# Input-norm row broadcast through DRAM, unpadded value tiles, an ordering hint on the attention-norm reciprocals, and a split last output accumulator

A Trainium2 kernel in Tile, reviewed for correctness before it was run.

## The reference

~~~python
import jax, jax.numpy as jnp
from jax import lax
import numpy as np
D_MODEL = 2048
BATCH = 1
SEQ = 512
DEPTH = 1
N_HEADS = 8
N_KV_HEADS = 2
HEAD_DIM = 128
ATTN_WIDTH = N_HEADS * HEAD_DIM
KV_WIDTH = N_KV_HEADS * HEAD_DIM
Q_BLOCK = 128
ROPE_THETA = 10000.0
ROPE_PAIRS = HEAD_DIM // 4
GRID_W = 64
LRU_WIDTH = D_MODEL // 2
LRU_BLOCKS = 8
LRU_BW = LRU_WIDTH // LRU_BLOCKS
LRU_C = 8.0
CONV_W = 4
CONV_PAD = (2, 1)
MIX_WIDTH = ATTN_WIDTH + LRU_WIDTH
IN_WIDTH = ATTN_WIDTH + 2 * KV_WIDTH + ATTN_WIDTH + 2 * LRU_WIDTH
SPLITS = (ATTN_WIDTH,
          ATTN_WIDTH + KV_WIDTH,
          ATTN_WIDTH + 2 * KV_WIDTH,
          2 * ATTN_WIDTH + 2 * KV_WIDTH,
          2 * ATTN_WIDTH + 2 * KV_WIDTH + LRU_WIDTH)
EPS = 1e-6
kernel_name = "hymba_griffin_axialrope_hybrid_block"
def rms_norm(x, w):
    xf = x.astype(jnp.float32)
    y = xf * lax.rsqrt(jnp.mean(xf * xf, axis=-1, keepdims=True) + EPS)
    return (y * w.astype(jnp.float32)).astype(x.dtype)
def axial_rope_tables(seq_len):
    rows = seq_len // GRID_W
    row = jnp.repeat(jnp.arange(rows, dtype=jnp.float32), GRID_W)
    col = jnp.tile(jnp.arange(GRID_W, dtype=jnp.float32), rows)
    inv_freq = ROPE_THETA ** (-jnp.arange(ROPE_PAIRS, dtype=jnp.float32) / ROPE_PAIRS)
    ang_r = row[:, None] * inv_freq[None, :]
    ang_c = col[:, None] * inv_freq[None, :]
    return jnp.cos(ang_r), jnp.sin(ang_r), jnp.cos(ang_c), jnp.sin(ang_c)
def rope_half(x, cos, sin):
    c = cos[None, :, None, :]
    s = sin[None, :, None, :]
    x1, x2 = jnp.split(x, 2, axis=-1)
    return jnp.concatenate([x1 * c - x2 * s, x2 * c + x1 * s], axis=-1)
def apply_axial_rope(x, tables):
    cr, sr, cc, sc = tables
    xf = x.astype(jnp.float32)
    x_row, x_col = jnp.split(xf, 2, axis=-1)
    out = jnp.concatenate([rope_half(x_row, cr, sr), rope_half(x_col, cc, sc)], axis=-1)
    return out.astype(x.dtype)
def attention_group(q, k, v, q_norm_w, k_norm_w):
    B, S, _ = q.shape
    G = N_HEADS // N_KV_HEADS
    tables = axial_rope_tables(S)
    q = rms_norm(q.reshape(B, S, N_HEADS, HEAD_DIM), q_norm_w)
    k = rms_norm(k.reshape(B, S, N_KV_HEADS, HEAD_DIM), k_norm_w)
    q = apply_axial_rope(q, tables)
    k = apply_axial_rope(k, tables)
    v = v.reshape(B, S, N_KV_HEADS, HEAD_DIM)
    scale = HEAD_DIM ** -0.5
    nb = S // Q_BLOCK
    q_blocks = q.reshape(B, nb, Q_BLOCK, N_KV_HEADS, G, HEAD_DIM).transpose(1, 0, 3, 4, 2, 5)
    k_t = k.transpose(0, 2, 1, 3)
    v_t = v.transpose(0, 2, 1, 3)
    def block(qb):
        s = jnp.einsum('bkgqd,bksd->bkgqs', qb.astype(jnp.float32), k_t.astype(jnp.float32)) * scale
        p = jax.nn.softmax(s, axis=-1)
        return jnp.einsum('bkgqs,bksd->bkgqd', p, v_t.astype(jnp.float32)).astype(q.dtype)
    out = lax.map(block, q_blocks)
    return out.transpose(1, 0, 4, 2, 3, 5).reshape(B, S, ATTN_WIDTH)
def block_diag(x, w):
    B, S, _ = x.shape
    xb = x.reshape(B, S, LRU_BLOCKS, LRU_BW)
    return jnp.einsum('bsnc,ncd->bsnd', xb, w).reshape(B, S, LRU_WIDTH)
def linear_scan(a, b, reverse):
    def op(c1, c2):
        a1, b1 = c1
        a2, b2 = c2
        return a1 * a2, a2 * b1 + b2
    _, h = lax.associative_scan(op, (a, b), axis=1, reverse=reverse)
    return h
def rg_lru_direction(xf, wa, ba, wx, bx, lam, reverse):
    r = jax.nn.sigmoid(block_diag(xf, wa) + ba)
    i = jax.nn.sigmoid(block_diag(xf, wx) + bx)
    log_a = -LRU_C * r * jax.nn.softplus(-lam)
    a = jnp.exp(log_a)
    mult = jnp.sqrt(-jnp.expm1(2.0 * log_a))
    return linear_scan(a, mult * (i * xf), reverse)
def lru_group(xr, conv_w, conv_b, lru_wa, lru_ba, lru_wx, lru_bx, lru_lambda):
    xc = lax.conv_general_dilated(xr, conv_w.astype(xr.dtype), window_strides=(1,),
                                  padding=[CONV_PAD],
                                  dimension_numbers=('NWC', 'WIO', 'NWC'),
                                  feature_group_count=LRU_WIDTH) + conv_b
    xf = xc.astype(jnp.float32)
    h_fwd = rg_lru_direction(xf, lru_wa[0].astype(jnp.float32), lru_ba[0].astype(jnp.float32),
                             lru_wx[0].astype(jnp.float32), lru_bx[0].astype(jnp.float32),
                             lru_lambda[0].astype(jnp.float32), reverse=False)
    h_bwd = rg_lru_direction(xf, lru_wa[1].astype(jnp.float32), lru_ba[1].astype(jnp.float32),
                             lru_wx[1].astype(jnp.float32), lru_bx[1].astype(jnp.float32),
                             lru_lambda[1].astype(jnp.float32), reverse=True)
    return (h_fwd + h_bwd).astype(xr.dtype)
def setup_inputs(seed: int = 0) -> dict:
    key = jax.random.key(seed)
    ks = jax.random.split(key, 16)
    f32 = jnp.float32
    x = jax.random.normal(ks[0], (BATCH, SEQ, D_MODEL), f32)
    norm_w = 1.0 + 0.02 * jax.random.normal(ks[1], (D_MODEL,), f32)
    w_in = jax.random.normal(ks[2], (D_MODEL, IN_WIDTH), f32) * D_MODEL ** -0.5
    q_norm_w = 1.0 + 0.02 * jax.random.normal(ks[3], (HEAD_DIM,), f32)
    k_norm_w = 1.0 + 0.02 * jax.random.normal(ks[4], (HEAD_DIM,), f32)
    conv_w = jax.random.normal(ks[5], (CONV_W, 1, LRU_WIDTH), f32) * CONV_W ** -0.5
    conv_b = 0.01 * jax.random.normal(ks[6], (LRU_WIDTH,), f32)
    lru_wa = jax.random.normal(ks[7], (2, LRU_BLOCKS, LRU_BW, LRU_BW), f32) * LRU_BW ** -0.5
    lru_ba = 0.01 * jax.random.normal(ks[8], (2, LRU_WIDTH), f32)
    lru_wx = jax.random.normal(ks[9], (2, LRU_BLOCKS, LRU_BW, LRU_BW), f32) * LRU_BW ** -0.5
    lru_bx = 0.01 * jax.random.normal(ks[10], (2, LRU_WIDTH), f32)
    u = jax.random.uniform(ks[11], (2, LRU_WIDTH), f32, minval=0.9, maxval=0.999)
    a0 = u ** (1.0 / LRU_C)
    lru_lambda = jnp.log(a0) - jnp.log1p(-a0)
    attn_norm_w = 1.0 + 0.02 * jax.random.normal(ks[12], (ATTN_WIDTH,), f32)
    lru_norm_w = 1.0 + 0.02 * jax.random.normal(ks[13], (LRU_WIDTH,), f32)
    w_out = jax.random.normal(ks[14], (MIX_WIDTH, D_MODEL), f32) * MIX_WIDTH ** -0.5
    return {"x": x, "norm_w": norm_w, "w_in": w_in, "q_norm_w": q_norm_w, "k_norm_w": k_norm_w,
            "conv_w": conv_w, "conv_b": conv_b, "lru_wa": lru_wa, "lru_ba": lru_ba,
            "lru_wx": lru_wx, "lru_bx": lru_bx, "lru_lambda": lru_lambda,
            "attn_norm_w": attn_norm_w, "lru_norm_w": lru_norm_w, "w_out": w_out}
def hybrid_layer(x, norm_w, w_in, q_norm_w, k_norm_w, conv_w, conv_b, lru_wa, lru_ba, lru_wx,
                 lru_bx, lru_lambda, attn_norm_w, lru_norm_w, w_out):
    h = rms_norm(x, norm_w)
    proj = jnp.einsum('bsd,de->bse', h, w_in)
    q, k, v, g_attn, xr, g_lru = jnp.split(proj, SPLITS, axis=-1)
    attn_out = attention_group(q, k, v, q_norm_w, k_norm_w)
    lru_out = lru_group(xr, conv_w, conv_b, lru_wa, lru_ba, lru_wx, lru_bx, lru_lambda)
    mixed = jnp.concatenate([rms_norm(attn_out, attn_norm_w) * jax.nn.silu(g_attn),
                             rms_norm(lru_out, lru_norm_w) * jax.nn.silu(g_lru)], axis=-1)
    return x + jnp.einsum('bse,ed->bsd', mixed, w_out)
def reference(x, norm_w, w_in, q_norm_w, k_norm_w, conv_w, conv_b, lru_wa, lru_ba, lru_wx,
              lru_bx, lru_lambda, attn_norm_w, lru_norm_w, w_out):
    for _ in range(DEPTH):
        x = hybrid_layer(x, norm_w, w_in, q_norm_w, k_norm_w, conv_w, conv_b, lru_wa, lru_ba,
                         lru_wx, lru_bx, lru_lambda, attn_norm_w, lru_norm_w, w_out)
    return x
_drawn_inputs = setup_inputs
def setup_inputs(seed=0):
    import zlib
    import numpy as np
    out = dict(_drawn_inputs(seed))
    spreads = {}
    factors = {'norm_w': 3.044,
     'q_norm_w': 7.885,
     'k_norm_w': 7.817,
     'lru_ba': 54.462,
     'lru_bx': 42.226,
     'attn_norm_w': 31.492,
     'lru_norm_w': 29.702,
     'conv_b': 3.218}
    for name, (base, spread) in spreads.items():
        noise = np.random.default_rng([zlib.crc32(name.encode()), seed]).standard_normal(out[name].shape)
        drawn = base * np.exp(spread * noise) if base else spread * noise
        out[name] = __import__('jax').numpy.asarray(drawn.astype(out[name].dtype))
    for name, factor in factors.items():
        out[name] = (out[name] * factor).astype(out[name].dtype)
    return out
~~~

## The kernel before

This version passed the check below.

Parts that the change does not touch are left out, as marked.

~~~python
import itertools
from contextlib import ExitStack
import numpy as np
import concourse.bass as bass
import concourse.tile as tile
from concourse import mybir
from concourse._compat import with_exitstack
from concourse.masks import make_identity
F32 = mybir.dt.float32
F32R = mybir.dt.float32r
AF = mybir.ActivationFunctionType
ALU = mybir.AluOpType
AX = mybir.AxisListType
P = 128
SEQ = 512
DM = 2048
KT = DM // P
NT = SEQ // P
HD = 128
NH = 8
NKV = 2
G = NH // NKV
NB = 8
EPS = 1e-6
GRID_W = 64
ROPE_PAIRS = HD // 4
ROPE_THETA = 10000.0
LRU_K2, LRU_B4 = 12, 9
AHEAD = 600
SOON = 150
WARM, WARM2 = 12, 7
BEGIN, STEPS, LATE = 11, 2, 3
H = 256
B = 32
TURNED = 5
NQ = P // B
C_Q, C_K, C_GA, C_XR, C_GL = 0, 1024, 1536, 2560, 3584
R_CW, R_CB, R_BA, R_BX, R_LAM, R_AN, R_LN, R_END = 0, 32, 40, 56, 72, 88, 96, 104
# ... lines 39 to 59 left out
):
# ... lines 61 to 64 left out
    def opened(name, side):
        pools[name] = tc.alloc_tile_pool(name=name, bufs=1, side=side, reuse_waits="tile")
# ... lines 67 to 77 left out
    opened("pad", "right").tile([P, 8], F32, name="pad")
# ... lines 79 to 81 left out
    ps = ctx.enter_context(tc.tile_pool(name="ps", bufs=4, space=bass.MemoryType.PSUM))
    dram = ctx.enter_context(tc.tile_pool(name="dram", bufs=1, space=bass.MemoryType.DRAM))
# ... lines 84 to 87 left out
    def x2():
        return pools["xw"].tile([P, SEQ], F32R, tag="x2", bufs=32, name=nm("x2"))
    def k2(dt=F32, shape=(P, SEQ)):
        return pools["lru"].tile(list(shape), dt, tag="k2", bufs=LRU_K2, name=nm("k2"))
    def b4(dt=F32, shape=(P, 2, SEQ)):
        return pools["lru"].tile(list(shape), dt, tag="b4", bufs=LRU_B4, name=nm("b4"))
    def at(tag, bufs, shape, dt=F32):
        return pools["att"].tile([P, *shape], dt, tag=tag, bufs=bufs, name=nm(tag))
    def ev(dt=F32):
        for pool, n in (("lru", 4), ("qkv", 4), ("fin", 4)):
            if pool in pools:
                return pools[pool].tile([P, SEQ], dt, tag="ev", bufs=n, name=nm("ev"))
    def pj():
        return ps.tile([P, SEQ], F32, tag="pj", name=nm("pj"))
    def mm():
        return ps.tile([P, SEQ], F32, tag="mm", name=nm("mm"))
    def const(shape, name, dt=F32):
        return cp.tile(list(shape), dt, tag=name, name=name)
    def f(ap):
        return ap.bitcast(F32)
    def mm3(acc, lh, ll, rh, rl, start, stop):
        nc.tensor.matmul(acc, lh, rh, start=start, stop=False)
        nc.tensor.matmul(acc, lh, rl, start=False, stop=False)
# ... lines 111 to 120 left out
    vec_st = const([R_END, P], "vec_st")
    def vec_load():
        for lo, src in (
            (R_CW, conv_w.rearrange("t o (n p) -> (t o n) p", p=P)),
# ... lines 125 to 133 left out
    vec = const([P, R_END], "vec")
    def columns(dst, src):
        n = src.shape[0]
        pt = mm()
# ... lines 138 to 143 left out
    def wraw(w, r0, c0, nk=1, queue=nc.sync):
        raw = wring.tile([P, 2, SEQ], F32, name=nm("wr"))
# ... lines 146 to 151 left out
    def wsplit(raw, k, copy=nc.scalar.copy):
        turn_of[0] += k
        pool = pools["wx" if "wx" in pools and turn_of[0] % 2 else "xw"]
        hi = pool.tile([P, SEQ], F32R, tag="wh", bufs=4, name=nm("wh"))
        lo = pool.tile([P, SEQ], F32R, tag="wl", bufs=4, name=nm("wl"))
# ... lines 157 to 169 left out
    def xload(c, nk=1):
        xc = b4(shape=(P, NT, 2 * P))
        for k in range(nk):
# ... lines 173 to 175 left out
            yield xc
    def behind(those):
        stack = ExitStack()
        for ins in those:
# ... lines 180 to 214 left out
    def put_aside(u, tag, bufs):
        aside_ = dram.tile([P, NQ, 2 * SEQ // NQ], F32, name=nm(tag), tag=tag, bufs=bufs)
        nc.sync.dma_start(aside_, u.rearrange("p b k t r -> p b (k t r)"))
        return aside_
    def bring_back(to, aside_):
        src = aside_.rearrange("(i c) b x -> b c i x", c=B)
        for b in range(NQ):
# ... lines 222 to 224 left out
    def in_order(v):
        return v.rearrange("p (t i r) -> p i t r", t=NT, i=NQ)
    def xchunk(c):
        with tc.high_priority(AHEAD):
            (xc,) = xload(c)
        yield
        if c < TURNED:
            with tc.high_priority(AHEAD):
                for k in range(2):
                    xturn(xc, 2 * c + k)
            if c == 2:
                yield
            with behind(split_done[2][1:] if c == 2 else ()):
                xsquare(xc, c)
            yield
            return
        u, back = (
            ring.tile([P, NQ, 2, NT, B], F32, name=nm("xu")) for ring in (aring, hring)
        )
        with tc.high_priority(AHEAD), tc.issue_after(squared[-1] if c == TURNED else split_done[3][1]):
            for t in range(NT):
                blocks(u, t, xc[:, t, :])
        yield
        with tc.high_priority(AHEAD):
            there = put_aside(u, "xd", KT // 2 - TURNED)
        with tc.issue_after(highs[TURNED - 1]):
            xsquare(xc, c)
        yield
        with tc.high_priority(AHEAD):
            bring_back(back, there)
        yield
        with tc.high_priority(AHEAD), behind(split_done[-1]):
            for k in range(2):
                kk = 2 * c + k
                xh[kk], xl[kk] = x2(), x2()
                hi, lo = (in_order(v) for v in (xh[kk], xl[kk]))
                v = back[:, :, k]
                nc.scalar.activation(v, v, AF.Identity, scale=nw[:, kk : kk + 1])
                x_parts[:] = nc.scalar.copy(hi, v).ins, nc.vector.tensor_sub(lo, v, f(hi)).ins
        yield
    last_pool = [None]
    def rsqrt_mean(dst, src, n, width):
        nc.gpsimd.tensor_scalar(dst, src, 1.0 / n, EPS, op0=ALU.mult, op1=ALU.add)
        last_pool[0] = nc.gpsimd.tensor_tensor(dst, dst, nhalf[:, :width], op=ALU.pow).ins
    rstd = const([P, NT], "rstd")
    rbc = const([P, SEQ], "rbc")
    def rows(dst, col, dg):
        shape = [P, NT, P]
        part = [const([P, NT], nm("part")) for _ in range(2)]
        parts = [dg() for _ in part]
        nc.vector.tensor_copy(part[0].bitcast(F32R), col)
        nc.vector.tensor_sub(part[1], col, part[0])
        for c, d in zip(part, parts):
            nc.vector.tensor_mul(
                d, ident[:, None, :].broadcast_to(shape), c[:, :, None].broadcast_to(shape)
            )
        yield
        pb = mm()
        for k, d in enumerate(parts):
            d = d.rearrange("p t q -> p (t q)")
            nc.tensor.matmul(pb, ones_r, d, start=k == 0, stop=k == 1)
        nc.vector.tensor_copy(dst, pb)
        yield
    def xstats():
        s = const([P, NT], "xsum")
        nc.vector.reduce_sum(s, ssq, axis=AX.X)
        rsqrt_mean(rstd, s, DM, NT)
        yield from rows(rbc, rstd, lambda: k2(F32R, (P, NT, P)))
    def proj_feat(c0, acc, first=None, given={}, take=None):
        acc += [pj() for _ in range(4)]
        for c in range(KT // 2):
            if c == 0 and first:
                for k, (wh, wl) in enumerate(first):
                    for j, (w, x_) in enumerate(((wh, xh), (wl, xh), (wh, xl))):
                        for e in range(4):
                            nc.tensor.matmul(
                                acc[e], w[:, e * P : (e + 1) * P], x_[k],
                                start=k == 0 and j == 0, stop=False,
                            )
                            if (j, e) in ((1, 1), (2, 3)):
# ... lines 305 to 308 left out
            if take:
                ws = take()
            else:
                ws = given[c] if c in given else wload(w_in, c * 2 * P, c0)
            for e in range(4):
                es = slice(e * P, (e + 1) * P)
                for k, (wh, wl) in enumerate(ws):
                    kk = 2 * c + k
                    mm3(acc[e], wh[:, es], wl[:, es], xh[kk], xl[kk], kk == 0, kk == KT - 1)
                yield c, e
    def tok_block(acc, w, r0, c0, lh, ll, nk):
        acc += [pj() for _ in range(NT)]
        for c in range(nk // 2):
            ws = wload(w, r0 + c * 2 * P, c0)
            for t in range(NT):
                ts_ = slice(t * P, (t + 1) * P)
                for k, (wh, wl) in enumerate(ws):
                    kk = 2 * c + k
                    mm3(acc[t], lh[kk][:, ts_], ll[kk][:, ts_], wh, wl, kk == 0, kk == nk - 1)
                yield c, t
    def proj_tok(c0, acc):
        yield from tok_block(acc, w_in, 0, c0, xh, xl, KT)
    def weave(fill, chain):
        for n in chain:
            for _ in range(n):
                next(fill, None)
    def drain(fill):
        for _ in fill:
            pass
    c1 = const([P, 2 * NB], "c1")
    c2 = const([P, 2 * NB], "c2")
    def lru_consts():
# ... lines 341 to 386 left out
    def lru_pair(n0, xrs, grs, steps, rest):
# ... lines 388 to 437 left out
        for b, n in enumerate((n0, n0 + 1)):
# ... lines 439 to 446 left out
            if b == 0:
                hp[n // 2] = hring.tile([P, 2, SEQ], F32, name=nm("hs"))
            nc.vector.tensor_add(hp[n // 2][:, b, :], i[:, 0, :], i[:, 1, :])
    def lru_squares():
        hsum = pools["rot"].tile([P, 2, SEQ], F32, tag="hsum", name="hsum")
        nc.scalar.activation(hsum, hp[0], AF.Square)
        for pair in hp[1:]:
            yield 2
            sq = pools["rot"].tile([P, 2, SEQ], F32, tag="hsq", bufs=1, name=nm("hsq"))
# ... lines 456 to 459 left out
    def rope_consts():
        rq, rk = (pools["rope"].tile([P, NT, 2, HD], F32, name=n, tag=n) for n in ("rq", "rk"))
# ... lines 462 to 474 left out
        return rq, rk
    def evac_tok(acc, tile_of):
        res = []
        with tc.high_priority():
# ... lines 479 to 483 left out
    def norm_rope(es, nh, tab):
        es = [e[:, : nh * HD].rearrange("p (h d) -> p h d", d=HD) for e in es]
        rs = []
        for e in es:
            r = pools["rot"].tile([P, nh], F32, tag=f"rr{nh}", bufs=NT, name=nm("rr"))
            for h in range(nh):
                sq = pools["rot"].tile([P, HD], F32, tag="sh", bufs=1, name=nm("sh"))
                nc.scalar.activation(sq, e[:, h, :], AF.Square, accum_out=r[:, h : h + 1])
            rsqrt_mean(r, r, HD, nh)
            rs.append(r)
        for t, (e, r) in enumerate(zip(es, rs)):
            sq = pools["rot"].tile([P, nh, HD], F32, tag="sq", bufs=2, name=nm("sq"))
            nc.vector.tensor_mul(e, e, r[:, :, None].broadcast_to([P, nh, HD]))
            for s in range(2):
                nc.vector.tensor_mul(
                    sq.rearrange("p h (a s d) -> p h a s d", s=2, d=32)[:, :, :, s, :],
                    e.rearrange("p h (a s d) -> p h a s d", s=2, d=32)[:, :, :, 1 - s, :],
                    tab[:, t, 1, :].rearrange("p (a s d) -> p a s d", s=2, d=32)[:, None, :, s, :]
                    .broadcast_to([P, nh, 2, 32]),
                )
            nc.vector.tensor_mul(e, e, tab[:, t, 0, :][:, None, :].broadcast_to([P, nh, HD]))
            nc.vector.tensor_add(e, e, sq)
        return es
    kth, ktl = [None] * NKV, [None] * NKV
    vh = [None] * NT
    vl = [None] * NT
    asides = []
    def sent(es, nh, *us):
        us = us or [
            pools["rot"].tile([P, NQ, 2, NT, B], F32, tag="uq", bufs=2, name=nm("uq"))
            for _ in range(nh // 2)
        ]
        for n, u in enumerate(us):
            for t, e in enumerate(es):
                blocks(u, t, e[:, 2 * n : 2 * n + 2].rearrange("p h d -> p (h d)"))
            yield
            asides.append(put_aside(u, "qd", 5))
    def landed(aside_):
        to = pools["qkv"].tile([P, NQ, 2, NT, B], F32, tag="lq", bufs=2, name=nm("lq"))
        bring_back(to, aside_)
        return to
    def split_head(pair, k, hi, lo):
        src = pair[:, :, k]
        hi, lo = (in_order(v) for v in (hi, lo))
        return nc.scalar.copy(hi, src).ins, nc.vector.tensor_sub(lo, src, f(hi)).ins
    def kv(es):
        turned_k = sent(norm_rope(es, NKV, rk), NKV)
        yield 20
        opened("wx", "right")
        for t in range(NT):
            vv = es[t][:, NKV * HD :]
            vt = aside(
                lambda *a: pools["qkv"].tile(*a, tag="v", bufs=NT, name=nm("v")), 2 * NKV * HD // H
            )
            vh[t], vl[t] = vt[:, 0, :], vt[:, 1, :]
            nc.scalar.copy(vh[t], vv)
            nc.vector.tensor_sub(vl[t], vv, f(vh[t]))
        yield from lru_squares()
        yield 2
        drain(turned_k)
        yield 6
        pair = landed(asides.pop(0))
        for h in range(NKV):
            yield (12, 4)[h]
            kt = pools["qkv"].tile([P, 2, SEQ], F32R, tag="kt", bufs=NKV, name=nm("kt"))
            kth[h], ktl[h] = kt[:, 0, :], kt[:, 1, :]
            those = split_head(pair, h, kth[h], ktl[h])
        parts = halved(
            sums["l"],
            lambda: pools["rope"].tile([P, SEQ], F32R, tag="kv", bufs=NT, name=nm("kv")),
            those,
        )
        yield 4
        spread(gbc, parts, NB * P)
    qs = {}
    def turned(h):
# ... lines 560 to 563 left out
    def weights(q, g, t, turned_, first=()):
        qh, ql = q
        tt = slice(t * P, (t + 1) * P)
        sc = mm()
        mm3(sc, qh[:, tt], ql[:, tt], kth[g], ktl[g], True, True)
        mx, sm = (at(n, 6, (1,)) for n in ("mx", "sm"))
        with ExitStack() as stack:
# ... lines 571 to 574 left out
            nc.scalar.activation(p, sc, AF.Exp, bias=mx, accum_out=sm)
        nc.vector.reciprocal(sm, sm)
        last_pool[0] = nc.gpsimd.tensor_scalar(p, p, sm, 0.0, op0=ALU.mult, op1=ALU.add).ins
        nc.vector.transpose(
            turned_[:, :, :, t % 2, :].rearrange("p a s c -> p s a c"),
            p.rearrange("p (s a c) -> p s a c", a=NQ, c=B),
        )
    def moved(turned_, half, his):
        aside_ = dram.tile([P, NQ, NT * H // NQ], F32, name=nm("pd"), tag="pd", bufs=2 * NH)
# ... lines 584 to 596 left out
    def values(h, hi, lo):
# ... lines 598 to 605 left out
        if h % 2 == 0:
            ap_[h // 2] = aring.tile([P, 2, SEQ], F32, name=nm("av"))
# ... lines 608 to 621 left out
    def attention():
# ... lines 623 to 628 left out
        for i in range(last + NT + LATE):
            h, t = divmod(i, NT)
            if i < last:
# ... lines 632 to 634 left out
                weights(qs[h], h // G, t, u, first)
                if t == 0 and 0 < h < NH - 1:
                    turned(h + 1)
                if t % 2:
                    units[i] = moved(u, t // 2, pts.setdefault(h, []))
            for j in (i - 1, i - 3):
                if j in units:
                    next(units[j])
            if i < 2:
                es = [e[:, 2 * i : 2 * i + 2] for e in rot]
                writes.append(sent(es, 2, at("u", 4, (NQ, 2, NT, B))))
                next(writes[i])
            elif i < 4:
                drain(writes[i - 2])
            if t == 2 and h % 2 and asides:
                next_pair()
            j = i - NT - LATE
            if j >= 0 and j % NT == NT - 1:
                hi, lo, *summed[:] = pts.pop(j // NT)
                values(j // NT, hi, lo)
            yield STEPS + (last <= i < last + NT)
    def gate(gs, pairs, row, sig):
        for e, g in enumerate(gs):
            if e == 0 or sig:
                ss = [sig()] if sig else gs
                with ExitStack() as stack:
                    for parts in pts.values():
                        if parts:
                            stack.enter_context(tc.issue_after(parts[-2]))
                    for s, src in zip(ss, [g] if sig else gs):
                        nc.scalar.activation(s, src, AF.Silu)
            s = ss[0] if sig else g
            yield 4
            dst = pairs[e // 2][:, e % 2, :]
            nc.vector.scalar_tensor_tensor(dst, dst, v1(row + e), s, op0=ALU.mult, op1=ALU.mult)
    def fin_s(shape=(P, SEQ), dt=F32):
        return pools["fin"].tile(list(shape), dt, tag="s", bufs=2, name=nm("s"))
    eps = const([P, 48], "eps")
    nc.gpsimd.memset(eps, EPS)
    def halved(src, tile_of, those=()):
        hi, lo = tile_of(), tile_of()
        with behind(those):
            nc.scalar.copy(hi, src)
            nc.vector.tensor_sub(lo, src, f(hi))
        return hi, lo
    def spread(dst, parts, n):
        pb = mm()
        for k, part in enumerate(parts):
            nc.tensor.matmul(pb, ones_r, part, start=k == 0, stop=k == 1)
        nc.scalar.activation(dst, pb, AF.Sqrt, scale=1.0 / n, bias=eps[:, :1])
        for t in range(NT):
            ts_ = slice(t * P, (t + 1) * P)
            nc.vector.reciprocal(dst[:, ts_], dst[:, ts_])
    gbc = const([P, SEQ], "gbc")
    def normed(pair):
        nc.vector.tensor_mul(pair, pair, gbc[:, None, :].broadcast_to([P, 2, SEQ]))
    P1, Q6, Q5, Q7, P2, Q3, Q4 = 0, 5, 4, 3, 2, 6, 1
    NP = DM // (2 * P)
    tokens = [slice(t * P, (t + 1) * P) for t in range(NT)]
    def seven(pair, hi, lo):
        src = pair.rearrange("p k (j e) -> p (k j) e", e=H)
        res = pools["fin"].tile([P, 4, H], F32, tag="t4", bufs=2, name=nm("t4"))
        a = nc.vector.tensor_sub
        a(res[:, 0:2], src[:, 0:1].broadcast_to([P, 2, H]), src[:, 1:3])
        a(res[:, 2], src[:, 1], res[:, 1])
        a(res[:, 3], src[:, 3], res[:, 2])
        for to, part in ((slice(0, 3), src[:, 1:4]), (slice(3, 7), res)):
            nc.scalar.copy(hi[:, to], part)
            nc.vector.tensor_sub(lo[:, to], part, f(hi[:, to]))
    def aside(tile_of, n):
        t = tile_of([P, n * H + 16], F32R)
        return t[:, 8 : 8 + n * H].rearrange("p (n e) -> p n e", e=H)
    def kept(pool, i):
        return [
            pools[pool].tile([P, 7, H], F32R, tag=f"{t}{i}", bufs=1, name=nm(t))
            for t in ("mh", "ml")
        ]
    split_of = [0]
    def split(*blocks):
        i = split_of[0] % 4
        split_of[0] += 1
        hi, lo = (
            pools["out" if i else "fin"].tile([P, 2, SEQ], F32R, tag=f"{t}{i}", bufs=1, name=nm(t))
            for t in ("wh", "wl")
        )
        n = 0
        for b in blocks:
            to = slice(n, n + b.shape[1])
            nc.scalar.copy(hi[:, to], b)
            nc.vector.tensor_sub(lo[:, to], b, f(hi[:, to]))
            n += b.shape[1]
        return hi, lo
    t1, t2, t4, t30, t31 = (
        dram.tile([NP, P, SEQ + 16], F32, name=t, tag=t)[:, :, :SEQ]
# ... lines 729 to 733 left out
    def copy_to(*pairs):
        with tc.issue_after(loads_done[nc.sync]):
            for dst, src in pairs:
                nc.sync.dma_start(dst, src)
    def add_to(dst, src):
        nc.gpsimd.dma_start(dst, src, accum_op=ALU.add)
    def first_sums():
        for m in range(NP + 1):
            if m < NP:
                copy_to(*((t3[g][m], block(m, 0, 2 * g)) for g in range(2)))
            if m:
                for g in range(2):
                    add_to(t3[g][m - 1], block(m - 1, 1, 2 * g))
            yield
        for m in range(NP):
            copy_to((t1[m], block(m, 0, 0)), (t2[m], t30[m]))
            yield
# ... lines 751 to 764 left out
    def in_wr(n=2):
        return wring.tile([P, n, SEQ], F32, name=nm("wr"))
    def in_av(n=2):
        return aring.tile([P, n, SEQ], F32, name=nm("wr"))
    def in_kept(tag):
        return lambda: pools["out"].tile([P, 2, SEQ], F32, tag=tag, bufs=1, name=nm("wr"))
    def in_fin(tag, bufs, n):
        return pools["fin"].tile([P, n, SEQ], F32, tag=tag, bufs=bufs, name=nm("wr"))
# ... lines 773 to 784 left out
    def feed1(g, i, got):
        m = mixed[i][0] // (2 * P)
        x_, y_ = next(places[g])(), next(places[g])()
        if g == 0:
            nc.sync.dma_start(x_[:, 0], t1[m])
            nc.sync.dma_start(x_[:, 1], block(m, 0, 1))
        else:
            nc.sync.dma_start(x_.rearrange("p j e -> p (j e)"), block(m, 0, 2 * g, 2))
        nc.sync.dma_start(y_[:, 0], t2[m] if g == 0 else block(m, 1, 2 * g))
        nc.sync.dma_start(y_[:, 1], t3[g][m])
        ys = [y_]
        if g:
# ... lines 797 to 805 left out
    def feed2(g, i, got):
        m = mixed[i][0] // (2 * P)
        x_ = in_wr()
        nc.sync.dma_start(x_.rearrange("p j e -> p (j e)"), block(m, 1, 2 * g, 2))
        if g == 0:
            z = in_av(1)
            nc.sync.dma_start(z[:, 0], t4[m])
        else:
            z = kept_t2.pop(i)
            nc.vector.tensor_add(z, z, x_[:, 1:2])
        yield
        got.append(split(x_))
        yield
        got.append(split(z))
        yield
    def outputs(work):
        order = [(g, n, i) for g in range(2) for n in range(2) for i in range(NP)]
        feeds, parts = [], []
        for g, n, i in order:
            parts.append([])
            feeds.append((feed1, feed2)[n](g, i, parts[-1]))
        def feed(u):
            if u < len(feeds):
                next(feeds[u])
        def product(dst, i, k, b, n):
            ah, al = (t[:, k] for t in mixed[i][1])
            bh, bl = (t[:, n] for t in b)
            for s in range(2):
                ts_ = slice(s * P, (s + 1) * P)
                for j, (lh, rh) in enumerate(((ah, bh), (ah, bl), (al, bh))):
                    nc.tensor.matmul(
                        dst[s], lh[:, ts_], rh, start=i == 0 and j == 0, stop=i == 7 and j == 2
                    )
        def banks(*kinds):
            return [[kind() for _ in range(2)] for kind in kinds]
        with tc.high_priority(SOON):
            for u in (0, 1, 0, 0, 1):
                feed(u)
        next(work)
        feed(1)
        next(work)
        feed(2)
        for g in range(2):
            xs = [
                pools["out"].tile([P, NT, SEQ], F32, tag=t, bufs=1, name=nm(t))
                for t in ("xt", "cb")
            ]
            def leave(t, j, queue, e0=0, e1=SEQ):
                c0 = (2 * g + j) * SEQ
                queue.dma_start(of[tokens[t], c0 + e0 : c0 + e1], xs[j][:, t, e0:e1])
            def last(t0, j, acc, cut=1):
                for s in range(2):
                    n = cut if s else 1
                    for e0 in range(0, SEQ, SEQ // n):
                        e1 = e0 + SEQ // n
                        to = xs[j][:, t0 + s, e0:e1]
                        nc.vector.tensor_add(to, to, acc[s][:, e0:e1])
                        queue = nc.scalar if e1 < SEQ else nc.sync
                        leave(t0 + s, j, queue if g else nc.gpsimd, e0, e1)
            p1, q5, q6, q7 = banks(*((mm, mm, pj, pj), (pj, mm, mm, pj))[g])
            for i in range(NP):
                u = 16 * g + i
                xb, yb = parts[u]
                product(p1, i, P1, xb, 1)
                if i < NP - 1:
                    product(q5, i, Q5, xb, 0)
                    next(work, None)
                    feed(u + 2)
                    product(q6, i, Q6, yb, 0)
                    product(q7, i, Q7, yb, 1)
                    feed(u + 2)
                    feed(u + 3)
                    continue
                for s in range(2):
                    nc.scalar.copy(xs[1][:, 2 + s], p1[s])
                product(q6, i, Q6, yb, 0)
                for s in range(2):
                    nc.vector.tensor_sub(xs[1][:, s], xs[1][:, 2 + s], q6[s])
                product(q5, i, Q5, xb, 0)
                for s in range(2):
                    nc.vector.tensor_sub(xs[0][:, 2 + s], q5[s], xs[1][:, s])
                feed(u + 2)
                product(q7, i, Q7, yb, 1)
                for s in range(2):
                    nc.vector.tensor_add(xs[0][:, s], q7[s], xs[0][:, 2 + s])
                feed(u + 2)
                for s in range(2):
                    nc.vector.tensor_sub(xs[1][:, s], xs[1][:, s], q7[s])
                feed(u + 3)
            def residual(m, j):
                xr = in_av() if g else in_fin("t4", 2, 2)
                c0 = (2 * g + j) * SEQ
                nc.gpsimd.dma_start(
                    xr,
                    xf[2 * m * P : 2 * (m + 1) * P, c0 : c0 + SEQ].rearrange("(t p) e -> p t e", p=P),
                )
                yield
                to = xs[j][:, 2 * m : 2 * m + 2]
                nc.vector.tensor_add(to, to, xr)
                if (m, j) == (0, 0):
                    for t in range(2):
                        leave(t, 0, nc.gpsimd)
                yield
            rs = [residual(n // 2, n % 2) for n in range(4)]
            next(rs[0]), next(rs[1])
            q3, p2, q4 = banks(*((mm, mm, pj), (pj, mm, mm))[g])
            takes = ((q3, Q3, 0, 0), (p2, P2, 0, 1), (q4, Q4, 1, 0))
            ends = ((2, 0), (2, 1), (0, 1))
            added = (2, 3, 4, 5) if g else (2, 3, 5, 6)
            for i in range(NP - 2 * g):
                u = 16 * g + NP + i
                for (dst, k, b, n), (t0, j) in zip(takes, ends):
                    product(dst, i, k, parts[u][b], n)
                    if i == NP - 1:
                        last(t0, j, dst)
                    if k == P2:
                        if i in added:
                            next(rs[added.index(i)])
                        if i in (2, 3):
                            next(rs[i])
                        feed(u + 2)
                feed(u + 2)
                feed(u + 3)
        for (dst, k, b, n), (t0, j) in zip(takes, ends):
            for i in (NP - 2, NP - 1):
                product(dst, i, k, parts[24 + i][b], n)
            last(t0, j, dst, 2 if k == Q4 else 1)
    ctx.enter_context(tc.manual_schedule(engines={mybir.EngineType.PE}))
    a1, a2, a3, a4, a5 = [], [], [], [], []
    warm, wv = mm(), ones.bitcast(mybir.dt.bfloat16)
    def busy(n):
        for _ in range(n):
            nc.tensor.matmul(warm[:, : 2 * P], wv[:, :P], wv, start=True, stop=True)
    opened("rope", "left")
    busy(WARM)
    s1 = ExitStack()
    s1.enter_context(tc.manual_schedule(engines={mybir.EngineType.SP}))
    s2 = ExitStack()
    s2.enter_context(
        tc.manual_schedule(engines={mybir.EngineType.Activation, mybir.EngineType.DVE})
    )
    given = {}
    with tc.high_priority():
        xs, ws = xload(0, 2), wraw(w_in, 0, C_XR, 2)
        nc.scalar.dma_start(nw_st, norm_w.rearrange("(k p) -> k p", p=P))
        xc, raw = next(xs), next(ws)
        next(xs), next(ws)
        table = const([P, 1], "table")
        nc.scalar.activation(table, ones[:, :1], AF.Exp)
        first = []
# ... lines 956 to 959 left out
        busy(WARM2)
    stats = xstats()
    chunks = [xchunk(c) for c in range(1, KT // 2)]
    raws = {}
    def fetch_x(c):
        with tc.high_priority(AHEAD):
            (raws[c],) = wraw(w_in, c * 2 * P, C_XR)
    def split_x(c):
        with tc.high_priority(AHEAD), behind(x_parts):
            given[c] = [wsplit(raws[c], k) for k in range(2)]
    moves = {
# ... lines 971 to 977 left out
    def move(step):
        for name in moves.get(step, "").split():
            n = int(name[1])
            if name[0] == "x":
                next(chunks[n - 1])
            else:
                (fetch_x if name[0] == "w" else split_x)(n)
    for step in proj_feat(C_XR, a1, first, given):
        if step is None:
            with tc.high_priority():
                first.append(wsplit(raw, 1))
                xturn(xc, 1)
            xsquare(xc, 0)
            move(None)
            given[1] = wload(w_in, 2 * P, C_XR)
            continue
        c, e = step
        move(step)
        if (c, e) == (1, 2):
            s2.close()
        if (c, e) == (4, 2):
            with tc.high_priority(AHEAD):
                vec_load()
        if (c, e) == (7, 1):
            columns(vec, vec_st)
        if (c, e) in ((4, 3), (KT // 2 - 1, 0)):
            with tc.high_priority(AHEAD), tc.issue_after(split_done[-1][1]):
                next(stats)
    s1.close()
    last_x = loads_done["lru"] = loads_done[nc.sync]
    lru_consts()
    fill = proj_feat(C_XR + SEQ, a2)
    wsums = itertools.chain(first_sums(), more_sums())
    def with_sums(fill, n, first=0, end=999):
        for k, _ in enumerate(fill):
            if first <= k < end and (k - first) % n == 0:
                next(wsums, None)
            yield
    fill = with_sums(fill, 8, 16)
    weave(fill, lru_half(0, a1))
# ... lines 1018 to 1020 left out
    def kv_proj():
        yield from proj_tok(C_K, a3)
        kvs.extend(
            evac_tok(
                a3, lambda: pools["rope"].tile([P, SEQ], F32, tag="kv", bufs=NT, name=nm("kv"))
# ... lines 1026 to 1029 left out
    opened("rot", "left")
    opened("qkv", "right")
    def q_proj(c0, acc):
        yield from proj_tok(c0, acc)
        rot[:] = norm_rope(evac_tok(acc, ev), G, rq)
    def both():
        yield from q_proj(C_Q, a4)
        drain(sent(rot, G))
        yield from q_proj(C_Q + SEQ, a5)
    fill = with_sums(both(), 3)
    weave(fill, kv(kvs))
    drain(fill)
    closed("rot", "rope", "wx")
    sums["a"] = const([P, SEQ], "asum")
    opened("att", "right")
    for shape, tag, bufs in (
        ([P, SEQ], "p", 3),
        ([P, 2, SEQ], "q", 2),
        ([P, NQ, NT, 2, B], "u", 4),
        ([P, NT, 2, NQ, H // NQ], "ph", 1),
        ([P, NT, 2, NQ, H // NQ], "pl", 1),
        ([P, NQ, NT, H // NQ], "pt", 2),
        ([P, 32], "pad", 1),
    ):
        pools["att"].tile(shape, F32, tag=tag, bufs=bufs, name=nm(tag))
# ... lines 1055 to 1065 left out
    def gates():
        todo = iter(())
        for n, (c0, row) in enumerate(((C_GL, R_LN), (C_GL + SEQ, R_LN + 4), (C_GA, R_AN))):
            acc, wait = [], 0
            for k, _ in enumerate(proj_feat(c0, acc, take=take)):
                if n == 0 and k >= 16 and k % 4 == 0:
                    normed(hp[k // 4 - 4])
                if wait == 0:
                    wait = next(todo, 99)
                wait -= 1
                yield
            evacs = evac_bc(acc, summed)
            if n < 2:
                todo = gate(evacs, hp[2 * n : 2 * n + 2], row, None)
            else:
                late.extend(evacs)
    for _ in range(3):
# ... lines 1083 to 1086 left out
    with tc.manual_schedule(engines={mybir.EngineType.SP}):
        weave(fill, attention())
    closed("att", "qkv")
    opened("fin", "right")
    for shape, tag, bufs in (
        [([P, 2, SEQ], t + "0", 1) for t in ("wh", "wl")]
        + [([P, SEQ], "s", 2), ([P, SEQ], "ev", 4)]
        + [([P, 7, H], f"{t}{i}", 1) for i in (3, 2, 1, 0) for t in ("mh", "ml")]
        + [([P, 4, H], "t4", 2)]
    ):
        pools["fin"].tile(shape, F32, tag=tag, bufs=bufs, name=nm(tag))
    mixed = [[(NH + 2 * q) * P, None] for q in range(4)] + [[2 * q * P, None] for q in range(4)]
    def build(i, pair, parts):
        mixed[i][1] = parts
        seven(pair, *parts)
    for q in range(4):
        build(q, hp[q], kept("fin", q))
    drain(fill)
    def later():
        with tc.high_priority():
            parts = halved(sums["a"], lambda: fin_s(dt=F32R))
        yield 2
        with tc.high_priority():
            spread(gbc, parts, NH * HD)
        yield 4
        for pair in ap_[:2]:
            normed(pair)
        yield 4
        todo = gate(late, ap_[:2], R_AN, fin_s)
        for _ in range(3):
            yield next(todo)
        build(4, ap_[0], [hring.tile([P, 7, H], F32R, name=nm(t)) for t in ("mh", "ml")])
        yield from todo
        for pair in ap_[2:]:
            normed(pair)
    acc = []
    wsums = last_sums()
    fill = with_sums(proj_feat(C_GA + SEQ, acc, take=take), 1, 8, 8 + 2 * NP)
    weave(fill, later())
    drain(fill)
    closed("xw")
    opened("out", "left")
    for shape, tag in (
        [([P, NT, SEQ], t) for t in ("xt", "cb")]
        + [([P, 7, H], f"{t}{i}") for i in (5, 7, 6) for t in ("ml", "mh")]
        + [([P, 2, SEQ], f"{t}{i}") for i in (3, 2, 1) for t in ("wl", "wh")]
    ):
        pools["out"].tile(shape, F32, tag=tag, bufs=1, name=nm(tag))
    def last_gates():
# ... lines 1136 to 1146 left out
        yield
    last = ExitStack()
    E = mybir.EngineType
    last.enter_context(tc.manual_schedule(engines={E.Activation, E.DVE, E.SP, E.Pool}))
    outputs(last_gates())
    last.close()
    closed("out", "wr", "cp")
    closed("fin", "hq", "pad")
# ... lines 1155 to 1164 left out
_INS = [
# ... lines 1166 to 1168 left out
def kernel(**inputs):
# ... lines 1170 to 1174 left out
    for name, a in given + [("rope", _rope_table())]:
        arrays[f"in_{name}_dram"] = a
        args.append(
            nc.dram_tensor(
# ... lines 1179 to 1181 left out
    args.append(nc.dram_tensor("out_0_dram", (1, SEQ, DM), F32, kind="ExternalOutput").ap())
# ... lines 1183 to 1187 left out
~~~

## The change

The change takes the broadcast of the input RMS factor off the tensor engine: the per-token column is turned with a 32x32 vector transpose, stored as one row in DRAM and read back into all partitions, and the vector-parameter load moves beside it. The value tiles lose their padding. The reciprocals of the attention norm are queued behind a recent weight split. At the end of the output projection the second half of `q4` is folded into the output early, so that only short half-width products in fresh banks remain before the last stores.

~~~diff
--- before.py
+++ after.py
@@ -267,30 +267,24 @@
         nc.gpsimd.tensor_scalar(dst, src, 1.0 / n, EPS, op0=ALU.mult, op1=ALU.add)
         last_pool[0] = nc.gpsimd.tensor_tensor(dst, dst, nhalf[:, :width], op=ALU.pow).ins
     rstd = const([P, NT], "rstd")
     rbc = const([P, SEQ], "rbc")
-    def rows(dst, col, dg):
-        shape = [P, NT, P]
-        part = [const([P, NT], nm("part")) for _ in range(2)]
-        parts = [dg() for _ in part]
-        nc.vector.tensor_copy(part[0].bitcast(F32R), col)
-        nc.vector.tensor_sub(part[1], col, part[0])
-        for c, d in zip(part, parts):
-            nc.vector.tensor_mul(
-                d, ident[:, None, :].broadcast_to(shape), c[:, :, None].broadcast_to(shape)
-            )
-        yield
-        pb = mm()
-        for k, d in enumerate(parts):
-            d = d.rearrange("p t q -> p (t q)")
-            nc.tensor.matmul(pb, ones_r, d, start=k == 0, stop=k == 1)
-        nc.vector.tensor_copy(dst, pb)
-        yield
     def xstats():
         s = const([P, NT], "xsum")
         nc.vector.reduce_sum(s, ssq, axis=AX.X)
         rsqrt_mean(rstd, s, DM, NT)
-        yield from rows(rbc, rstd, lambda: k2(F32R, (P, NT, P)))
+        across, along = k2(shape=(P, B)), k2(shape=(P, B))
+        nc.gpsimd.memset(across, 0.0)
+        nc.vector.tensor_copy(across[:, :NT], rstd)
+        nc.vector.transpose(along, across)
+        yield
+        row = dram.tile([1, SEQ], F32, name="rows", tag="rows")
+        to = row.rearrange("o (t b r) -> (o b) t r", b=NQ, r=B)
+        for b in range(NQ):
+            nc.sync.dma_start(to[b], along[b * B : b * B + NT])
+        yield
+        nc.sync.dma_start(rbc, row.broadcast_to([P, SEQ]))
+        yield
     def proj_feat(c0, acc, first=None, given={}, take=None):
         acc += [pj() for _ in range(4)]
         for c in range(KT // 2):
             if c == 0 and first:
@@ -531,11 +525,9 @@
         yield 20
         opened("wx", "right")
         for t in range(NT):
             vv = es[t][:, NKV * HD :]
-            vt = aside(
-                lambda *a: pools["qkv"].tile(*a, tag="v", bufs=NT, name=nm("v")), 2 * NKV * HD // H
-            )
+            vt = pools["qkv"].tile([P, 2, NKV * HD], F32R, tag="v", bufs=NT, name=nm("v"))
             vh[t], vl[t] = vt[:, 0, :], vt[:, 1, :]
             nc.scalar.copy(vh[t], vv)
             nc.vector.tensor_sub(vl[t], vv, f(vh[t]))
         yield from lru_squares()
@@ -676,16 +668,17 @@
         with behind(those):
             nc.scalar.copy(hi, src)
             nc.vector.tensor_sub(lo, src, f(hi))
         return hi, lo
-    def spread(dst, parts, n):
+    def spread(dst, parts, n, those=()):
         pb = mm()
         for k, part in enumerate(parts):
             nc.tensor.matmul(pb, ones_r, part, start=k == 0, stop=k == 1)
         nc.scalar.activation(dst, pb, AF.Sqrt, scale=1.0 / n, bias=eps[:, :1])
         for t in range(NT):
             ts_ = slice(t * P, (t + 1) * P)
-            nc.vector.reciprocal(dst[:, ts_], dst[:, ts_])
+            with behind(those):
+                nc.vector.reciprocal(dst[:, ts_], dst[:, ts_])
     gbc = const([P, SEQ], "gbc")
     def normed(pair):
         nc.vector.tensor_mul(pair, pair, gbc[:, None, :].broadcast_to([P, 2, SEQ]))
     P1, Q6, Q5, Q7, P2, Q3, Q4 = 0, 5, 4, 3, 2, 6, 1
@@ -700,11 +693,8 @@
         a(res[:, 3], src[:, 3], res[:, 2])
         for to, part in ((slice(0, 3), src[:, 1:4]), (slice(3, 7), res)):
             nc.scalar.copy(hi[:, to], part)
             nc.vector.tensor_sub(lo[:, to], part, f(hi[:, to]))
-    def aside(tile_of, n):
-        t = tile_of([P, n * H + 16], F32R)
-        return t[:, 8 : 8 + n * H].rearrange("p (n e) -> p n e", e=H)
     def kept(pool, i):
         return [
             pools[pool].tile([P, 7, H], F32R, tag=f"{t}{i}", bufs=1, name=nm(t))
             for t in ("mh", "ml")
@@ -826,16 +816,17 @@
             feeds.append((feed1, feed2)[n](g, i, parts[-1]))
         def feed(u):
             if u < len(feeds):
                 next(feeds[u])
-        def product(dst, i, k, b, n):
+        def product(dst, i, k, b, n, ss=range(2), es=slice(None), ends_=(0, NP - 1)):
             ah, al = (t[:, k] for t in mixed[i][1])
             bh, bl = (t[:, n] for t in b)
-            for s in range(2):
+            for s in ss:
                 ts_ = slice(s * P, (s + 1) * P)
                 for j, (lh, rh) in enumerate(((ah, bh), (ah, bl), (al, bh))):
                     nc.tensor.matmul(
-                        dst[s], lh[:, ts_], rh, start=i == 0 and j == 0, stop=i == 7 and j == 2
+                        dst[s][:, es], lh[:, ts_], rh[:, es],
+                        start=i == ends_[0] and j == 0, stop=i == ends_[1] and j == 2,
                     )
         def banks(*kinds):
             return [[kind() for _ in range(2)] for kind in kinds]
         with tc.high_priority(SOON):
@@ -852,17 +843,14 @@
             ]
             def leave(t, j, queue, e0=0, e1=SEQ):
                 c0 = (2 * g + j) * SEQ
                 queue.dma_start(of[tokens[t], c0 + e0 : c0 + e1], xs[j][:, t, e0:e1])
-            def last(t0, j, acc, cut=1):
-                for s in range(2):
-                    n = cut if s else 1
-                    for e0 in range(0, SEQ, SEQ // n):
-                        e1 = e0 + SEQ // n
-                        to = xs[j][:, t0 + s, e0:e1]
-                        nc.vector.tensor_add(to, to, acc[s][:, e0:e1])
-                        queue = nc.scalar if e1 < SEQ else nc.sync
-                        leave(t0 + s, j, queue if g else nc.gpsimd, e0, e1)
+            def last(t0, j, acc, ss=range(2), e0=0, e1=SEQ):
+                for s in ss:
+                    to = xs[j][:, t0 + s, e0:e1]
+                    nc.vector.tensor_add(to, to, acc[s][:, e0:e1])
+                    queue = nc.scalar if e1 < SEQ else nc.sync
+                    leave(t0 + s, j, queue if g else nc.gpsimd, e0, e1)
             p1, q5, q6, q7 = banks(*((mm, mm, pj, pj), (pj, mm, mm, pj))[g])
             for i in range(NP):
                 u = 16 * g + i
                 xb, yb = parts[u]
@@ -914,9 +902,14 @@
             added = (2, 3, 4, 5) if g else (2, 3, 5, 6)
             for i in range(NP - 2 * g):
                 u = 16 * g + NP + i
                 for (dst, k, b, n), (t0, j) in zip(takes, ends):
-                    product(dst, i, k, parts[u][b], n)
+                    if g and i == NP - 3 and k == Q4:
+                        product(dst, i, k, parts[u][b], n, (0,))
+                        product(dst, i, k, parts[u][b], n, (1,), ends_=(0, i))
+                        nc.vector.tensor_add(xs[j][:, t0 + 1], xs[j][:, t0 + 1], dst[1])
+                    else:
+                        product(dst, i, k, parts[u][b], n)
                     if i == NP - 1:
                         last(t0, j, dst)
                     if k == P2:
                         if i in added:
@@ -926,11 +919,17 @@
                         feed(u + 2)
                 feed(u + 2)
                 feed(u + 3)
         for (dst, k, b, n), (t0, j) in zip(takes, ends):
-            for i in (NP - 2, NP - 1):
-                product(dst, i, k, parts[24 + i][b], n)
-            last(t0, j, dst, 2 if k == Q4 else 1)
+            pieces = [(dst, (0, 1), 0, SEQ, (0, NP - 1))]
+            if k == Q4:
+                pieces = [(dst, (0,), 0, SEQ, (0, NP - 1))] + [
+                    ((None, pj()), (1,), e0, e0 + H, (NP - 2, NP - 1)) for e0 in (0, H)
+                ]
+            for to, ss, e0, e1, ends_ in pieces:
+                for i in (NP - 2, NP - 1):
+                    product(to, i, k, parts[24 + i][b], n, ss, slice(e0, e1), ends_)
+                last(t0, j, to, ss, e0, e1)
     ctx.enter_context(tc.manual_schedule(engines={mybir.EngineType.PE}))
     a1, a2, a3, a4, a5 = [], [], [], [], []
     warm, wv = mm(), ones.bitcast(mybir.dt.bfloat16)
     def busy(n):
@@ -994,15 +993,17 @@
         c, e = step
         move(step)
         if (c, e) == (1, 2):
             s2.close()
-        if (c, e) == (4, 2):
-            with tc.high_priority(AHEAD):
-                vec_load()
         if (c, e) == (7, 1):
             columns(vec, vec_st)
-        if (c, e) in ((4, 3), (KT // 2 - 1, 0)):
+        if (c, e) == (4, 3):
             with tc.high_priority(AHEAD), tc.issue_after(split_done[-1][1]):
+                next(stats)
+        if (c, e) == (5, 0):
+            with tc.high_priority(AHEAD):
+                next(stats)
+                vec_load()
                 next(stats)
     s1.close()
     last_x = loads_done["lru"] = loads_done[nc.sync]
     lru_consts()
@@ -1106,9 +1107,9 @@
         with tc.high_priority():
             parts = halved(sums["a"], lambda: fin_s(dt=F32R))
         yield 2
         with tc.high_priority():
-            spread(gbc, parts, NH * HD)
+            spread(gbc, parts, NH * HD, split_done[turn_of[0] - 2][1:])
         yield 4
         for pair in ap_[:2]:
             normed(pair)
         yield 4
~~~

## The check

The check is the build for the chip, then a run in the instruction-level simulator with its race detector on. The run must end, and the outputs must be finite and agree with the reference within bounds. The ways it can end:

A. it passes
B. a data race: two accesses to the same memory (SBUF, PSUM or DRAM) that nothing orders, a PSUM bank conflict among them
C. a semaphore race: a wait that different increments can meet, or an increment or clear that is not ordered with a wait and can change what the wait sees
D. deadlock or hang: instructions wait on each other for ever, whether the build finds the cycle, the simulator stops, or the run times out
E. NaN or inf turns up in an output or on the way
F. wrong values: finite, but they differ from the reference by more than the check allows
G. a read of memory that was never written or still holds another tile's data, or an access out of bounds
H. the build refuses the kernel: no space, an operand or instruction that the hardware rules do not allow, or a check of the builder such as low-precision accumulation
I. the chip stops the program with an error

## The review, before the run

**Row broadcast, layout.** `across[:, :NT]` holds `rstd[p, t]`. The blockwise transpose gives `along[32b + t, r] = rstd[32b + r, t]`. `to[b]` is a [4, 32] view with strides 128 and 1 at offset 32b, and its source `along[b * B : b * B + NT]` has the same shape. Row element 128t + 32b + r is therefore token t·128 + (32b + r). That is the order the old identity-times-ones product gave, now without the hi/lo rounding.

**Uninitialised reads.** The Pool memset covers all 32 columns of `across` before the transpose reads them. The four stores fill 4·4·32 = 512 elements of `row`, and all are read.

**Ordering.** `row` is a pool tile, so the load into `rbc` waits on all four stores, as `put_aside` and `bring_back` already rely on. `along` is freed after the stores. The `k2` tag still gets two tiles from 12 slots; the smaller shape fits the tag's maximum size.

**Generator steps.** `xstats` has three yields. It is advanced once at (4,3) and twice at (5,0), so the load is traced. The old call at (7,0) is gone.

**SP in program order (the main deadlock suspicion).** The stores now hold SP until the statistics exist.
- These need `ssq`, whose writers were already traced by (4,3) in the passing version.
- Through `issue_after(split_done[-1][1])` they also need the latest weight split, whose raw load is earlier on SP.
- Its `wh` slot (4 buffers, two chunks) can wait for chunk 3's matmuls at worst. `proj_feat` yields (5,0) after tracing matmuls on `xh[10]` and `xh[11]`, so that data's DMAs also precede the stores. No cycle closes.
- `columns(vec, vec_st)` at (7,1) still follows `vec_load`.

**Builder view.** `"o (t b r) -> (o b) t r"` merges a size-1 dimension of stride 512 with one of stride 32 and size 4. It is legal if size-1 strides are ignored, and a strict stride check would refuse it. This line deserves the least trust. The removed `rows` and `aside` have no remaining use in the code shown.

**Value tiles.** [P, 2, 256] gives the same `vt[:, 0, :]` and `vt[:, 1, :]` shapes in F32R. The pool shrinks by 4·64 bytes, so space is not at risk. Later right-side pools shift, but reuse waits follow tiles.

**`spread`.** The default `()` gives an empty stack. With `split_done[turn_of[0] - 2][1:]` the reciprocals follow an already traced split. That split waits only on loads and PE work, and none of that work needs `gbc` before the output stage. The index itself depends on code not shown.

**Output tail.**
- For g = 1 the main loop runs i = 0..5. At i = 5 = NP − 3, `q4[1]` closes with `ends_=(0, i)` and is added to `xs[1][:, 1]`. `q4[0]` stays open and stops at i = 7.
- The pieces for s = 1 start at i = 6 and stop at i = 7 in two fresh `pj()` tiles. Each covers the columns that `last` reads, so every product is added exactly once.
- The other additions into `xs` are on DVE in program order. The store queues and halves are as before.
- `pj` has four slots. `p1` and `q7` are dead by then and `q3` holds two, so two remain for the new tiles. They are separate banks, so `start` clears no other group.
- The new DVE add waits for PE at i = 5, which needs only `parts[29]`. The splits for `parts[31]` reuse slots freed by products at i = 5, and only the second comes after this add. There is no cycle.

**Numerics.** The tail only changes summation order, and `rbc` is slightly more exact.

Chances: A 80%, B 3%, C 1%, D 5%, E 1%, F 2%, G 2%, H 5%, I 1%.

Forecast: A

## The result

The version passed the check. It also gave the right result on a Trainium2 chip.

## Which parts matter

Each of these was run through the same check:

- the change without its part at lines 271 to 292 (from `def rows(dst, col, dg):`) of the kernel before: was refused by the build ("StopIteration:  /   line 1191, in kernel: hybrid_kernel(tc, *args) /   line 1012, in hybrid_kernel: next(stats)")

## Why

The check passed, and the chip gave the right result. The one run with a part left out decides one point only; the rest below is read from the code.

**Generator steps.** The new `xstats` has three `yield`s. It is advanced once at `(4, 3)` and twice at `(5, 0)`, so all three stages are traced. The removed `rows` had two. With the old body under the new driver, the build stopped with "StopIteration:" at "next(stats)". The body and the calls have to change together. A missing third call would be the opposite slip: the load into `rbc` would never be traced, and later readers would find it unwritten. That case was not run.

**Layout.** The transpose works in 32x32 blocks, so `along[32b + t, r]` is `rstd[32b + r, t]`. `to[b]` has offset 32b and strides 128 and 1, so each value lands at element 128t + 32b + r, which is its token number. The four stores cover 4 · 4 · 32 = 512 elements. A view with `t` and `b` exchanged would keep the shape and give finite wrong values (not run). `nc.gpsimd.memset(across, 0.0)` fills the 28 columns that the copy of `rstd` leaves. Without it, the transpose would read columns of `across` that nothing had written (not run).

**Store, then load.** `row` is a pool tile, so the framework makes the read `nc.sync.dma_start(rbc, row.broadcast_to([P, SEQ]))` wait for the stores. Queue order alone would not do this.

**SP order.** The stores are traced at `(5, 0)` and wait for `rstd`, hence for every write of `ssq`. For the chunks sent through DRAM, `xsquare(xc, c)` reads `xc`, not the data brought back. As data, the statistics therefore need no `bring_back` load. The split that they are queued behind, through `tc.issue_after(split_done[-1][1])`, can itself follow brought-back data through `behind(x_parts)`, but that split and the loads it follows are traced before the statistics and so before the stores. The earlier version traced its first statistics step at `(4, 3)` too, so the squares precede it. Had the squares read `back`, its loads would have had to be traced before that step as well (not run).

**Split `q4`.** For g = 1 the loop runs i = 0 to 5. At i = 5, `q4[1]` closes with `ends_=(0, i)` and is added into `xs[1][:, 1]`. The two pieces then take i = 6 and 7 with `(NP - 2, NP - 1)`, so each starts its own group. With the default `ends_`, no matmul would start these groups. On the chip they could then add to what `p1` or `q7` left in the bank, which would be wrong values (not run). Each piece writes the columns `e0:e1` that `last` reads.

**Banks.** In the second half, `p1` and `q7` hold the four `pj` slots. `q3` then takes two and the new pieces take the other two, after the earlier tiles have been read.

**Value tiles and `spread`.** The slices `vt[:, 0, :]` and `vt[:, 1, :]` keep their shapes. The default `those=()` leaves the other call of `spread` as it was.

The evidence does not test these parts one by one. It does not show that the new order is faster, and the index `turn_of[0] - 2` rests on lines left out above.

## On a chip

For this version the chip run gave the right result, though how many runs were made is not shown. For the store to `row` followed by its load on the same queue, the Trainium skill's page "DMA: Bandwidth & Descriptors" says that the queue does not order such a pair and that only the completion semaphore does. That the framework supplies this wait is read from the code's use of a pool tile.

## The review in hindsight

The forecast was right. The step that decided most was the count under "Generator steps": "It is advanced once at (4,3) and twice at (5,0)". The run with the old `rows` kept confirms that this count had to match, since its two `yield`s could not serve three calls.

The place named as least trustworthy, the view `"o (t b r) -> (o b) t r"`, was accepted by the build. The doubt was fair, because the rules for merging a size-1 dimension are not in the code shown.

Two points are thinner than they sound. "`rbc` is slightly more exact" is a claim about numerics that no run measures. The deadlock paragraph argues from weight slots and chunk 5, which the ordering edge to the weight split needs, but it takes the data side from the passing version: it does not say that `xsquare(xc, c)` reads the chunk as loaded, so the squares read nothing that a `bring_back` moves.

## What to carry to other kernels

When a helper written as a generator is rewritten, count its `yield`s against every `next` in the driver; here the old body under the new driver was refused with StopIteration. When a DMA reads what another DMA wrote, look for the wait on the first one's completion, since sharing a queue does not order them. When an accumulation group is cut in two, check that each part has its own starting matmul: the Trainium skill's page "PSUM — Partial Sum Buffer" says that a group without one adds to old data wherever the written bits are set. Check also that no other group is still open in the bank where a part starts, because on trn2 the start clears the written bits of the whole bank in the quadrants it writes.
